# A change to a kernel

A Trainium2 kernel in Tile. Each change is traced through the code before it is run; then its result is given, and at the end why.

## The inputs

From the reference program:

~~~python
D_MODEL = 1024
BATCH = 1
SEQ = 1024
DEPTH = 1
DEC_BATCH = 1
DEC_SEQ = 32
PAST_LEN = 2048
CHUNK = 64
N_META = 16
D_CONV = 512
CONV_WIDTH = 31
N_HEADS = 8
N_KV_HEADS = 2
HEAD_DIM = 64
D_ATTN = N_HEADS * HEAD_DIM
D_KV = N_KV_HEADS * HEAD_DIM
WINDOW = 128
WIN_CHUNKS = WINDOW // CHUNK
N_BUCKETS = 32
MAX_DISTANCE = 256
D_FF = 2816
FFN_CONV_WIDTH = 3
D_IN = 2 * D_CONV + D_ATTN + 2 * D_KV
EPS = 1e-6
NEG_INF = -1e30
kernel_name = 'hymba_conformer_swa_sink_stream_step'
_drawn_inputs = setup_inputs
def setup_inputs(seed: int = 0) -> dict:
    key = jax.random.key(seed)
    ks = jax.random.split(key, 24)
    def nrm(k, shape, s):
        return jax.random.normal(k, shape, jnp.float32) * s
    win = min(WINDOW, PAST_LEN)
    return {
        'x_prompt': nrm(ks[0], (BATCH, SEQ, D_MODEL), 1.0),
        'x_sample': nrm(ks[1], (DEC_BATCH, DEC_SEQ, D_MODEL), 1.0),
        'cache_k_meta': nrm(ks[2], (DEPTH, DEC_BATCH, N_META, N_KV_HEADS, HEAD_DIM), 1.0),
        'cache_v_meta': nrm(ks[3], (DEPTH, DEC_BATCH, N_META, N_KV_HEADS, HEAD_DIM), 1.0),
        'cache_k_win': nrm(ks[4], (DEPTH, DEC_BATCH, win, N_KV_HEADS, HEAD_DIM), 1.0),
        'cache_v_win': nrm(ks[5], (DEPTH, DEC_BATCH, win, N_KV_HEADS, HEAD_DIM), 1.0),
        'state_conv_a': nrm(ks[6], (DEPTH, DEC_BATCH, CONV_WIDTH - 1, D_CONV), 0.5),
        'state_conv_ffn': nrm(ks[7], (DEPTH, DEC_BATCH, FFN_CONV_WIDTH - 1, D_FF), 0.5),
        'meta_tokens': nrm(ks[8], (N_META, D_MODEL), 1.0),
        'rel_bias_table': nrm(ks[9], (N_BUCKETS, N_HEADS), 0.5),
        'norm_mix': 1.0 + nrm(ks[10], (DEPTH, D_MODEL), 0.05),
        'w_in': nrm(ks[11], (DEPTH, D_MODEL, D_IN), D_MODEL ** -0.5),
        'conv_dw_w': nrm(ks[12], (DEPTH, CONV_WIDTH, D_CONV), CONV_WIDTH ** -0.5),
        'conv_dw_b': nrm(ks[13], (DEPTH, D_CONV), 0.01),
        'conv_ln_g': 1.0 + nrm(ks[14], (DEPTH, D_CONV), 0.05),
        'conv_ln_b': nrm(ks[15], (DEPTH, D_CONV), 0.01),
        'attn_sinks': nrm(ks[16], (DEPTH, N_HEADS), 1.0),
        'w_out': nrm(ks[17], (DEPTH, D_CONV + D_ATTN, D_MODEL), (D_CONV + D_ATTN) ** -0.5),
        'norm_ffn': 1.0 + nrm(ks[18], (DEPTH, D_MODEL), 0.05),
        'w_up': nrm(ks[19], (DEPTH, D_MODEL, 2 * D_FF), D_MODEL ** -0.5),
        'ffn_dw_w': nrm(ks[20], (DEPTH, FFN_CONV_WIDTH, D_FF), FFN_CONV_WIDTH ** -0.5),
        'ffn_dw_b': nrm(ks[21], (DEPTH, D_FF), 0.01),
        'w_down': nrm(ks[22], (DEPTH, D_FF, D_MODEL), D_FF ** -0.5),
        'norm_final': 1.0 + nrm(ks[23], (D_MODEL,), 0.05),
    }
def setup_inputs(seed=0):
    import zlib
    import numpy as np
    out = dict(_drawn_inputs(seed))
    spreads = {}
    factors = {'conv_dw_b': 6.566, 'conv_ln_b': 8.0, 'attn_sinks': 8.0, 'ffn_dw_b': 8.0}
    for name, (base, spread) in spreads.items():
        noise = np.random.default_rng([zlib.crc32(name.encode()), seed]).standard_normal(out[name].shape)
        drawn = base * np.exp(spread * noise) if base else spread * noise
        out[name] = jnp.asarray(drawn.astype(out[name].dtype))
    for name, factor in factors.items():
        out[name] = (out[name] * factor).astype(out[name].dtype)
    return out
~~~

## The kernel

This version passes the check below. Parts that the changes do not touch are left out, as marked.

~~~python
import math
from contextlib import nullcontext
import numpy as np
import concourse.bacc as bacc
import concourse.bass as bass
import concourse.tile as tile
from concourse import mybir
from concourse.bass_utils import run_bass_kernel_spmd
F32 = mybir.dt.float32
F32R = mybir.dt.float32r
AF = mybir.ActivationFunctionType
ALU = mybir.AluOpType
PSUM = bass.MemoryType.PSUM
DRAM = bass.MemoryType.DRAM
P = 128
D = 1024
KD = D // P
NMETA = 16
SEQ = 1024
NPR = NMETA + SEQ
NS = 32
T = NPR + NS
CHUNK = 64
# ... lines 24 to 27 left out
DFF = 2816
NF = DFF // P
GF = 2
NG = NF // GF
FW = 3
# ... lines 33 to 38 left out
H0 = NMETA - 4
OB = ((H0, 336 - H0), (336, 384), (720, 352))
# ... lines 41 to 44 left out
AW = (336 - H0, 384, ACCW - 720)
# ... lines 46 to 79 left out
AH = (1, 2, 1, 3, 5, 4, 5)
AG = (('00', '02'), ('h',), ('l',), ('10',), ('12',))
AT = (1, 8)
AT2 = 13
AFE = (0, 3, 18, 19)
GXW = FW - 1 + NPR + FW - 1 + NS
GOW = GXW - (FW - 1)
GS = NPR + FW - 1
MW = NMETA + 1
SEG = 3 * CHUNK
SCW = SEG + MW
KW = SEQ + MW * (-(-SEQ // SEG))
NPRE = 10
# ... lines 93 to 98 stand in the diff
SQB = ((1, 7), (2, 7), (2, 7))
SQD = ((0, 7), (2, 7), (2, 7))
RM = ((27, 31, 41), (45, 48, 53), (56, 59, 63))
VR = 16
BW = SEG + 2 * NMETA
SSW = 128 + NS + NMETA + 1
def _offsets(sizes):
    out, at = {}, 0
    for name, n in sizes:
        out[name] = (at, n)
        at += n
    return out, at
# ... lines 111 to 117 stand in the diff
        return nc.dram_tensor(name, shape, F32, kind="ExternalOutput").ap()
    xT = din("xT", P, KD, T)
    win = din("win", 14, P, KD, P)
    woa = din("woa", 8, P, 4, P)
    woc = din("woc", 8, P, 4, P)
    wup = din("wup", NF, 2, P, KD, P)
    wdn = din("wdn", KD, P, NF, P)
    prm = din("prm", P, NPRM)
    cst = din("cst", P, 4, P)
    oh = din("oh", NB, LINE)
    tab = din("tab", NB, 8)
    snk = din("snk", 8)
    g3r = din("g3r", D)
# ... lines 131 to 134 left out
    yT = dout("yT", P, KD, T - NMETA)
# ... lines 136 to 144 left out
    cfo = dout("cfo", P, NF, 4)
    with tile.TileContext(nc, schedule_with_timeline_sim=True) as tc:
        with tc.tile_pool(name="cons", bufs=1) as cp, tc.tile_pool(name="wp", bufs=2) as wp, \
                tc.tile_pool(name="xp", bufs=1) as xp, tc.tile_pool(name="dr", bufs=1, space=DRAM) as dp:
            body(nc, tc, cp, wp, xp, dp, locals())
    return nc
def body(nc, tc, cp, wp, xp, dp, io):
# ... lines 152 to 155 left out
    def pool(name, side):
        cm = tc.tile_pool(name=name, bufs=1, side=side, reuse_waits="tile")
# ... lines 158 to 160 left out
    def new(pl, name, *shape, dt=F32):
        return pl.tile([P, *shape], dt, tag=name, name=name)
# ... lines 163 to 166 left out
    stout = cp.tile([P, NF, 4], F32, tag="stout", name="stout")
    def pcol(name, i):
        o, _ = PRM[name]
# ... lines 170 to 177 left out
    rbt = new(xp, "rb", T)
# ... lines 179 to 181 left out
    for z, name, b in ((HI, "hi", 0), (HI, "hi", 2), (LO, "lo", 2), (HI, "hi", 1), (LO, "lo", 1), (LO, "lo", 0)):
        z[b] = new(ph, f"{name}{b}", KD, TB[b][1], dt=F32R)
    cC, pc = pool("acc", "left")
    acc = new(pc, "acc", NCV, ACCW)
    cG, pg = pool("glu", "left")
    glu = new(pg, "glu", NCV, EXTW)
    def flat(v):
        return v.rearrange("p a b -> p (a b)")
    def wload(src, dma_lo=False, dst=None):
        raw = wp.tile([P, 1024], F32, tag="raw", name="raw")
        nc.sync.dma_start(raw, src)
        hi, lo = dst or (wp.tile([P, 1024], F32R, tag="whi", name="whi"),
                         wp.tile([P, 1024], F32R, tag="wlo", name="wlo"))
        nc.scalar.copy(hi, raw)
        if dma_lo:
            nc.scalar.activation(lo, raw, AF.Copy, scale=-1.0)
            nc.gpsimd.dma_start(lo, raw, accum_op=ALU.add)
        else:
            nc.vector.tensor_tensor(out=lo, in0=raw, in1=hi.bitcast(F32), op=ALU.subtract)
        return hi, lo
    def wraw(src):
        raw = wp.tile([P, 1024], F32, tag="raw", name="raw")
        nc.sync.dma_start(raw, src)
        return raw
    def wsplit(raw, dst=None, dve=False):
        hi, lo = dst or (wp.tile([P, 1024], F32R, tag="whi", name="whi"),
                         wp.tile([P, 1024], F32R, tag="wlo", name="wlo"))
        nc.scalar.copy(hi, raw)
        if dve:
            nc.vector.tensor_tensor(out=lo, in0=raw, in1=hi.bitcast(F32), op=ALU.subtract)
        else:
            nc.scalar.activation(lo, raw, AF.Copy, scale=-1.0)
            nc.gpsimd.dma_start(lo, raw, accum_op=ALU.add)
        return hi, lo
    def split(hi, lo, src):
        nc.scalar.copy(hi, src)
        nc.vector.tensor_tensor(out=lo, in0=src, in1=hi.bitcast(F32), op=ALU.subtract)
    def mm3(ps, ks, whi, wlo, xhi, xlo, first=True, last=True):
# ... lines 220 to 224 left out
    def rms_steps(sums, c, div, R, root=False):
        parts = sums if isinstance(sums, list) else [sums]
        n = parts[0].shape[-1]
        subs = list(range(0, n - P, P)) + [n - P]
        ns = len(subs)
        fold = root and ns < 3
        ss = R[:, 400:400 + ns]
        v, t, r = (stat[:, c + ns * i:c + ns * i + ns] for i in range(3))
        if root:
            r = rootr[:, :ns]
        for i, at in enumerate(subs):
            for j, z in enumerate(parts):
                nc.tensor.matmul(ss[:, i:i + 1], z[:, at:at + P], ones[:, 0:1], start=j == 0, stop=j == len(parts) - 1)
        if root:
            nc.scalar.activation(r, ss, AF.Sqrt, scale=1.0 / div, bias=eps)
        nc.vector.tensor_scalar(out=v, in0=ss, scalar1=1.0 / div, scalar2=EPS, op0=ALU.mult, op1=ALU.add)
        if root:
            nc.vector.reciprocal(r, r)
        else:
            nc.gpsimd.tensor_tensor(out=r, in0=v, in1=mhalf[:, :ns], op=ALU.pow)
        nc.vector.scalar_tensor_tensor(out=t, in0=r, scalar=-0.5, in1=r, op0=ALU.mult, op1=ALU.mult)
        nc.vector.tensor_tensor(out=t, in0=t, in1=v, op=ALU.mult)
        if not fold:
            nc.vector.scalar_tensor_tensor(out=r, in0=t, scalar=1.5, in1=r, op0=ALU.add, op1=ALU.mult)
# ... lines 249 to 256 left out
        for i, at in enumerate(subs):
# ... lines 258 to 266 left out
        nc.scalar.activation(hi, x, AF.Copy, scale=g)
        nc.vector.scalar_tensor_tensor(out=lo, in0=x, scalar=g, in1=hi.bitcast(F32), op0=ALU.mult, op1=ALU.subtract)
    diag = [cp.tile([P, P], F32, tag=f"diag{i}", name=f"diag{i}") for i in range(4)]
    cPS = tc.tile_pool(name="psA", bufs=1, space=PSUM, reuse_waits="tile")
    pa = cPS.__enter__()
    spots = []
    def mmt():
        if spots:
            return pa.tile([P, 512], F32, tag=spots[-1], name=spots.pop())
        return pa.tile([P, 512], F32, tag="mm", name="mm", bufs=3)
# ... lines 277 to 283 left out
    for b, (t0, n) in enumerate(TB):
        if b == 0:
            pre = [[wp.tile([P, 1024], F32 if t == "raw" else F32R, tag=t, name=t) for t in ("raw", "whi", "wlo")]
                   for c in range(2)]
        for k in range(0, KD, 2):
            if b == 0 and k % 4 == 0:
                for c in range(2):
                    raw, hi, lo = (z[:, k * P:k * P + 512] for z in pre[c])
# ... lines 292 to 294 left out
        if b == 0:
            pre = [z[1:] for z in pre]
# ... lines 297 to 306 left out
        for _ in range(2):
# ... lines 308 to 363 left out
    def chain_taps(n):
        for _ in range(n):
# ... lines 366 to 369 left out
            at = T - (a1 - a0)
# ... lines 371 to 385 left out
        with tc.high_priority(offset=-1000000):
# ... lines 387 to 400 left out
    def bias_setup():
# ... lines 402 to 408 left out
        line = pa.tile([P, 512], F32, tag="s2", name="line", bufs=2)
# ... lines 410 to 416 left out
        t2 = acc[:, 2, 0:4 * BW]
# ... lines 418 to 422 left out
        t3 = acc[:, 3, :]
# ... lines 424 to 457 left out
        for i in range(3):
            at = i * CHUNK + NMETA
# ... lines 460 to 483 left out
    slot = [0]
# ... lines 485 to 487 left out
        ps = mmt()[:, :n]
# ... lines 489 to 498 left out
    def in_evac(c, b, ps):
# ... lines 500 to 530 left out
        else:
# ... lines 532 to 538 left out
            at = 0
            if b == 0:
                qput(qm[:, q, H0:], H0, NMETA)
                at = NMETA
# ... lines 543 to 564 left out
        while pend and pend[0][1] in ready:
# ... lines 566 to 572 left out
        for ps in in_mm(b, w, lead(c, b)):
# ... lines 574 to 587 left out
    def v_rows():
# ... lines 589 to 592 left out
        for dst, off, cs in ((va, 0, [[0]] + [range(i, min(i + 4, NCH)) for i in range(1, NCH, 4)]),
                             (vb, 128, [[1]] + [range(i, min(i + 4, NCH)) for i in range(2, NCH, 4)])):
            for cc in cs:
                vt = pa.tile([P, 512], F32, tag="s2", name="vt", bufs=2)
                for i, c in enumerate(cc):
                    at, n = window(c)
# ... lines 599 to 608 left out
        for ps in zip(*(in_mm(b, pre[c]) for c, b in step)):
# ... lines 610 to 618 left out
    raws = []
# ... lines 620 to 622 left out
    def take(dst=None, dve=False):
# ... lines 624 to 641 left out
    for _ in bias_steps:
        pass
    for _ in vr:
# ... lines 645 to 651 left out
    for f in (SEQ - 128, SEQ - 64):
        at = f + MW * (f // SEG + 1)
# ... lines 654 to 826 left out
    def after_glu():
# ... lines 828 to 835 left out
        for step in AG:
            for op in step:
                if op == "h":
                    raw = raws.pop(0)
                    hi, lo = (wp.tile([P, 1024], F32R, tag=t, name=t) for t in ("whi", "wlo"))
# ... lines 841 to 855 left out
    def ah_mm(m2, i, b):
        hi, lo = woav[m2][i]
        ps = mmt()[:, :OB[b][1]]
# ... lines 859 to 883 left out
    for _ in range(PF):
# ... lines 885 to 902 left out
        for _ in range(min(FILL[i], left)):
# ... lines 904 to 921 left out
    for _ in later:
        pass
    for _ in ahs:
# ... lines 925 to 927 left out
    def ln(b):
# ... lines 929 to 943 left out
        for p in range(1, NCV):
            nc.vector.tensor_tensor(out=zs[0], in0=zs[0], in1=zs[p], op=ALU.add)
        yield LNW[2]
        rms = rms_steps(zs[0], 27 + (b % 2) * 9, DCONV, mu)
        next(rms)
        squared.append(b)
        yield LNW[3]
        next(rms)
        yield LNW[4]
        R = next(rms)
        for p in range(NCV):
            nc.vector.tensor_tensor(out=a[p], in0=a[p], in1=R, op=ALU.mult)
        yield LNW[5]
        for p in range(NCV):
            nc.scalar.activation(a[p], a[p], AF.Silu, scale=pcol("lg", p), bias=pcol("lb", p))
        yield LNW[6]
        while not CVH:
            yield 1
        for p in range(NCV):
            with tc.high_priority(offset=-1000000) if b else nullcontext():
                for lo_, hi_, o in pieces(b, 0, SOFF, OB):
                    split(CVH[b][:, p, lo_:hi_], CVL[b][:, p, lo_:hi_], acc[:, p, o:o + hi_ - lo_])
# ... lines 966 to 969 left out
    ticks, begun, due = [0], [], []
    def tick():
        ticks[0] += 1
        for b, g in enumerate(lns):
            if len(due) == b:
                if ticks[0] < LN0 or begun and ticks[0] < begun[-1] + LNS or any(t[0] <= b for t in tapq):
                    return
                begun.append(ticks[0])
                due.append(ticks[0])
            if ticks[0] >= due[b]:
                due[b] = ticks[0] + next(g, 1000)
    whl, wres, squared, CVH, CVL = {}, [], [], [], []
    def open_cv():
# ... lines 983 to 985 left out
        for b, (t0, n) in enumerate(OB):
            CVH.append(new(pd, f"cvh{b}", 4, n, dt=F32R))
            CVL.append(new(pd, f"cvl{b}", 4, n, dt=F32R))
        for m in range(2):
            wres.append((new(pd, f"wrh{m}", 1024, dt=F32R), new(pd, f"wrl{m}", 1024, dt=F32R)))
    groups = [(m2, i, b) for m2 in range(2) for b in (1, 2) for i in range(2)]
    groups += [(2, i, b) for i in range(2) for b in range(3)] + [(3, i, b) for b in range(3) for i in range(2)]
    for g, (m2, i, b) in enumerate(groups):
        if m2 not in woav:
            woav[m2] = halves(woas.pop(0))
        for k, ps in enumerate(ah_mm(m2, i, b)):
# ... lines 997 to 1008 left out
    if not CVH:
        taps(1e9)
        while len(squared) < 3:
# ... lines 1012 to 1018 left out
    BH = new(ph, "bh", KD, T - H0, dt=F32R)
    BL = new(ph, "bl", KD, T - H0, dt=F32R)
    rbg = new(ph, "rbg", GXW)
    nc.gpsimd.memset(rbg[:, GS:GS + 2], 1.0)
    xd = dp.tile([P, KD, T - H0], F32, tag="xd", name="xd")
    yd = dp.tile([NF, P, T], F32, tag="yd", name="yd")
    yq = dp.tile([2, P, 7, 2, 4, DN], F32, tag="yq", name="yq")
    def conv_half(b, rms):
        t0, n = OB[b]
        at = t0 - H0
        for i, m in enumerate(2 * h + j for h in WOC for j in range(2)):
            hi, lo = whl[m // 2][m % 2]
            ps = mmt()[:, :n]
            for k in range(4):
                mm3(ps, [k], lambda k: hi[:, k, :], lambda k: lo[:, k, :], lambda k: CVH[b][:, k, :],
                    lambda k: CVL[b][:, k, :], k == 0, k == 3)
                tick()
            nc.vector.tensor_tensor(out=X[b][:, m, :], in0=X[b][:, m, :], in1=ps, op=ALU.add)
            sq_sum(X[b][:, m, :], rb[b][:, :n], acc[:, i % 4, t0:t0 + n], i, nc.gpsimd)
            gsplit(BH[:, m, at:at + n], BL[:, m, at:at + n], X[b][:, m, :], pcol("g2", m))
            if i % 2:
                nc.sync.dma_start(xd[:, m - 1:m + 1, at:at + n], X[b][:, m - 1:m + 1, :])
            if rms and i in RS:
                next(rms)
        for _ in rms or ():
            pass
    def rms2(b, pl, tag):
        R = pl.tile([P, 512], F32, tag=tag, name="R", bufs=2)
        rms = rms_steps(rb[b][:, :OB[b][1]], (b % 2) * 9, D, R)
        for _ in range(2):
            next(rms)
            yield
        z = next(rms)
        for lo_, hi_, o in pieces(b, FW - 1, GS, OB):
            nc.scalar.copy(rbg[:, o:o + hi_ - lo_], z[:, lo_:hi_])
        yield
    for b in range(3):
        for _ in lns[b]:
# ... lines 1057 to 1059 left out
    close(cG)
    close(cC)
    cT, pt_ = pool("t", "left")
    THI = [new(pt_, f"th{p}", 3, 4, n, dt=F32R) for p, n in enumerate(PNS)]
    TLO = [new(pt_, f"tl{p}", 3, 4, n, dt=F32R) for p, n in enumerate(PNS)]
    gx0 = new(pt_, "gx0", GXW)
    cR, pr = pool("tr", "left")
    traw = [new(pr, f"traw{i}", 3 * PNS[0]) for i in range(3)]
    hraw = [new(pr, f"hraw{i}", PNS[0]) for i in range(2)]
    t4s = [rbt[:, 0:4 * PNS[0]], new(pr, "t4", 4 * PNS[1])]
    close(cPS)
    with tc.tile_pool(name="psB", bufs=1, space=PSUM, reuse_waits="tile") as pf:
        def mmt():
# ... lines 1073 to 1079 stand in the diff
        free = []
        def hilo(hi, lo, raw):
            nc.scalar.copy(hi, raw)
            nc.vector.tensor_tensor(out=lo, in0=raw, in1=hi.bitcast(F32), op=ALU.subtract)
        def kv(z):
            return z.rearrange("p (a b) -> p a b", b=P)
        def up_src(f, u):
            return d.wup[f, u].rearrange("p a b -> p (a b)")
        def up_srcs(f):
            return up_src(f, 0), up_src(f, 1)
        class Up:
            pass
        ups = {}
# ... lines 1093 to 1122 stand in the diff
                      6: (kv(h12)[:, 4:8], kv(l12)[:, 4:8]), 7: (kv(h34)[:, 0:4], kv(l34)[:, 0:4]),
                      3: (kv(h34)[:, 4:8], kv(l34)[:, 4:8])}
            yield
        def form(q, p, n, e=0):
            a = PAT[p] - H0 + (q in (3, 4)) * PNS[p]
            if q < 5:
                k = 4 * (q in (2, 3))
                return BH[:, k:k + 4, a - e:a + n], BL[:, k:k + 4, a - e:a + n]
            return THI[p][:, q - 5, :, :n], TLO[p][:, q - 5, :, :n]
        def product(ps, q, p, key, n, first, e):
            hi, lo = ups[key].prod[q]
            xh, xl = form(q, p, n, e)
            for j in range(4):
                for w, x, i in ((hi, xh, 0), (hi, xl, 1), (lo, xh, 2)):
                    nc.tensor.matmul(ps, w[:, j, :], x[:, j, :], start=first and j + i == 0, stop=j == 3 and i == 2,
                                     skip_group_check=True)
        def x_cols(k, a, n):
            out = []
            for b, (t0, w) in enumerate(OB):
                lo_, hi_ = max(a, t0), min(a + n, t0 + w)
                if lo_ < hi_:
                    out.append((lo_ - a, hi_ - a, X[b][:, k, lo_ - t0:hi_ - t0]))
            return out
        def t_stage(p):
            n = PNS[p]
            t4 = t4s[p][:, 0:4 * n].rearrange("p (a b) -> p a b", a=4)
            def less(out, k, a, z):
                for lo_, hi_, x in x_cols(k, a, n):
                    nc.vector.scalar_tensor_tensor(out=out[:, lo_:hi_], in0=x, scalar=pcol("g2", k), in1=z[:, lo_:hi_],
                                                   op0=ALU.mult, op1=ALU.subtract)
            late = None
            for j in range(4):
                h, tr = hraw[j % 2][:, :n], traw[j % 3][:, 0:3 * n].rearrange("p (a b) -> p a b", a=3)
                hi, lo = THI[p][:, :, j, :], TLO[p][:, :, j, :]
                for lo_, hi_, x in x_cols(j, PAT[p], n):
                    nc.scalar.activation(h[:, lo_:hi_], x, AF.Copy, scale=pcol("g2", j))
                less(tr[:, 0], j, PAT[p] + n, h)
                less(tr[:, 1], 4 + j, PAT[p] + n, tr[:, 0])
                nc.vector.tensor_tensor(out=tr[:, 2], in0=tr[:, 1], in1=h, op=ALU.subtract)
                less(t4[:, j], 4 + j, PAT[p], tr[:, 1])
                nc.scalar.copy(hi, tr)
                if late:
                    nc.vector.tensor_tensor(out=late[1], in0=late[2], in1=late[0].bitcast(F32), op=ALU.subtract)
                late = hi, lo, tr
                if j == 3:
                    nc.vector.tensor_tensor(out=lo, in0=tr, in1=hi.bitcast(F32), op=ALU.subtract)
                yield
        def t4_stage(p):
            n = PNS[p]
            b = PAT[p] - H0 + n
            hilo(BH[:, 0:4, b:b + n], BL[:, 0:4, b:b + n], t4s[p][:, 0:4 * n].rearrange("p (a b) -> p a b", a=4))
# ... lines 1174 to 1181 left out
        def gate_done(f):
            G, Tm, _ = rows_of(f)
            nc.vector.tensor_tensor(out=G[:, NMETA:], in0=G[:, NMETA:], in1=rbg[:, NMETA:], op=ALU.mult)
            nc.gpsimd.tensor_copy(stout[:, f, 0:2], G[:, NPR:NPR + 2])
            nc.gpsimd.tensor_copy(stout[:, f, 2:4], G[:, GXW - 2:GXW])
            nc.vector.tensor_scalar(out=Tm[:, NMETA:], in0=G[:, NMETA:GOW], scalar1=pcol("fw", f * FW),
                                    scalar2=pcol("fb", f), op0=ALU.mult, op1=ALU.add)
            for k in range(1, FW):
                nc.vector.scalar_tensor_tensor(out=Tm[:, NMETA:], in0=G[:, NMETA + k:k + GOW],
                                               scalar=pcol("fw", f * FW + k), in1=Tm[:, NMETA:],
                                               op0=ALU.mult, op1=ALU.add)
            nc.scalar.activation(Tm[:, NMETA:], Tm[:, NMETA:], AF.Silu)
            nc.vector.tensor_tensor(out=Tm[:, NMETA:], in0=Tm[:, NMETA:], in1=rbg[:, NMETA + FW - 1:], op=ALU.mult)
        def y_done(f):
            G, Tm, Y = rows_of(f)
            tt_ = nc.vector.tensor_tensor
            tt_(out=Y[:, NMETA:NPR], in0=Y[:, NMETA:NPR], in1=Tm[:, NMETA:NPR], op=ALU.mult)
            gated[0] = tt_(out=Y[:, NPR:T], in0=Y[:, NPR:T], in1=Tm[:, GS:GOW], op=ALU.mult).ins
            if not 2 <= f < 18:
                nc.sync.dma_start(yd[f][:, NMETA:T], Y[:, NMETA:T])
                return
            c, i = divmod((f - 2) // 2, 4)
            def halves_of(z):
                z = z[:, NMETA:T].rearrange("p (a b c) -> p b a c", b=2, c=DN)
                return z[:, 0], z[:, 1]
            def put(q, z):
                nc.sync.dma_start(yq[c, :, q - 1, :, i, :], z)
            def form_row(z, at=0):
                return z[:, at:at + 2 * DN].rearrange("p (a c) -> p a c", c=DN)
            if f % 2 == 0:
                b11, b12 = halves_of(Y)
                t1 = form_row(Tm)
                tt_(out=t1, in0=b12, in1=b11, op=ALU.subtract)
                put(1, b11)
                put(5, t1)
                return
            _, Te, Ye = rows_of(f - 1)
            b12, t1 = halves_of(Ye)[1], form_row(Te)
            b21, b22 = halves_of(Y)
            t2, t4, t3 = form_row(G), form_row(G, 2 * DN), form_row(Tm)
            tt_(out=t3, in0=b22, in1=b12, op=ALU.subtract)
            tt_(out=t2, in0=b22, in1=t1, op=ALU.subtract)
            tt_(out=t4, in0=b21, in1=t2, op=ALU.subtract)
            for q, z in ((6, t2), (2, b21), (7, t3), (3, b22), (4, t4)):
                put(q, z)
        SEQ_, SEQL = (1, 5, 6, 2, 7, 3, 4), (1, 6, 7, 5, 3, 2, 4)
        FIRST = (1, 5, 2)
        BANK = {1: 0, 6: 0, 7: 0, 4: 0, 5: 1, 3: 1, 2: 2}
        OUT = {1: (0, 0), 2: (0, 0), 5: (1, 1), 6: (0, 1), 7: (1, 1), 3: (0, 1), 4: (1, 0)}
        def up_dst(f):
            G, _, Y = rows_of(f)
            def dst(row, blk, p):
                n = PNS[p]
                a = PAT[p] + blk * n
                if row:
                    return [(0, n, Y[:, a:a + n])]
                e = 0 if blk else HALO[p]
                return [(lo_, hi_, G[:, o:o + hi_ - lo_]) for lo_, hi_, o in g_pieces(a - e, n + e)]
            return dst
# ... lines 1241 to 1249 stand in the diff
                    banks[k] = mmt()[:, :ns[p] + e]
                ps = banks[k][:, banks[k].shape[-1] - ns[p] - e:]
                product(ps, q, p, key, ns[p], q in FIRST, e)
                copy = fresh and (OUT[q], p) not in begun
                begun.add((OUT[q], p))
                for lo_, hi_, z in dst(*OUT[q], p):
                    if copy:
                        nc.scalar.copy(z, ps[:, lo_:hi_])
# ... lines 1258 to 1266 stand in the diff
            y_done(f)
        region = tc.manual_schedule(engines={mybir.EngineType.PE})
        region.__enter__()
        last_rms = rms2(2, pf, "nm")
        def group(f, u, p, c, mid=None):
            e = 0 if u or c else HALO[p]
            n = PNS[p] + e
            a = PAT[p] + c * PNS[p] - e
            ps = mmt()[:, :n]
            hi, lo = ups[f, u]
            for k in range(KD):
                if mid and k == KD // 2:
                    mid()
                mm3(ps, [k], lambda k: hi[:, k, :], lambda k: lo[:, k, :], lambda k: BH[:, k, a - H0:a - H0 + n],
                    lambda k: BL[:, k, a - H0:a - H0 + n], k == 0, k == KD - 1)
            G, _, Y = rows_of(f)
            if u:
                nc.scalar.copy(Y[:, a:a + n], ps)
            else:
                for lo_, hi_, o in g_pieces(a, n):
                    nc.scalar.copy(G[:, o:o + hi_ - lo_], ps[:, lo_:hi_])
# ... lines 1288 to 1292 left out
        def rms_step():
            with tc.high_priority():
                next(last_rms)
        for i in range(4):
# ... lines 1297 to 1299 left out
            next(t0s)
        w_plain(1, 0, *plain[:2])
        for i in range(4):
            group(0, 1, i // 2, i % 2)
            if i == 0:
                with tc.high_priority():
                    next(last_rms)
                gate_done(0)
            if i == 1:
                next(t1s)
        w_plain(1, 1, *plain[2:])
        next(t1s)
        y_done(0)
        gate_start(1)
        for i, (u, p, c) in enumerate(((0, 1, 0), (0, 1, 1), (0, 0, 0), (1, 1, 0), (1, 1, 1), (0, 0, 1), (1, 0, 0), (1, 0, 1))):
            group(1, u, p, c)
            if i in (0, 2):
                next(t1s)
            if i == 4:
                t4_stage(1)
                close(cR)
# ... lines 1321 to 1326 stand in the diff
                next(forms)
            if i > 4:
                next(forms)
            if i == 5:
                gate_done(1)
        t4_stage(0)
        for _ in forms:
            pass
        y_done(1)
        ny = T - NMETA
        def row(q, p):
            a = (q - 5) * 4 * PNS[p]
            return [flat(z[p].rearrange("p a b c -> p (a b) c"))[:, a:a + ny] for z in (THI, TLO)]
        arow = row(7, 0), row(7, 1)
        crow = row(5, 0), row(5, 1), row(6, 0), row(6, 1)
        late = [rbt[:, 0:ny], gx0[:, 0:ny], rbg[:, 0:ny]]
        class Feed:
# ... lines 1344 to 1346 left out
            def fill(self):
                while self.jobs and self.stages:
                    dst, src, view = self.jobs.pop(0)
                    z = self.stages.pop(0)
                    raw = view(z)
                    nc.sync.dma_start(raw, src)
                    self.ready.append((dst, raw, z))
            def take(self, keep=True):
                dst, raw, z = self.ready.pop(0)
                hilo(*dst, raw)
# ... lines 1357 to 1359 left out
        def f_job(c, q, p):
            return (form(q, p, DN), yq[c, :, q - 1, p], lambda z: z[:, 0:4 * DN].rearrange("p (a b) -> p a b", b=DN))
        def y_job(dst, f, a=0, n=T - NMETA):
            return [z[:, a:a + n] for z in dst], yd[f][:, NMETA + a:NMETA + a + n], lambda z: z[:, 0:n]
        def w_job(dst, i, k, f0, f1):
            return (dst, d.wdn[i * k:i * k + k, :, f0:f1, :].rearrange("m p a b -> p m (a b)"),
# ... lines 1366 to 1370 left out
        def fraw():
            return wp.tile([P, 1024], F32, tag="raw", name="raw")
        def d_mm(ps, w, rows, t0, n):
            at = t0 - NMETA
            mm3(ps, range(len(rows)), lambda k: w[0][:, k * P:k * P + P], lambda k: w[1][:, k * P:k * P + P],
                lambda k: rows[k][0][:, at:at + n], lambda k: rows[k][1][:, at:at + n])
        pairs = [(q, p) for q in SEQ_ for p in range(2)]
        def dn_forms(c, mp):
            src = [d.wdn[2 * mp + i, :, 8 * c + 2:8 * c + 10, :].rearrange("p a b -> p (a b)") for i in range(2)]
            g, u = fraw(), fraw()
            return w_forms(("d", c, mp), src, (g, u[:, 0:512], u[:, 512:]))
        def run(gen, forms, hook=None, at=(1, 3, 5, 7, 9, 11, 13)):
            for i, (q, p) in enumerate(gen):
                for _ in range(at.count(i) if forms else 0):
                    next(forms, None)
                if hook:
                    hook(q, p)
# ... lines 1388 to 1395 stand in the diff
        feeda = Feed([y_job(arow[0], 0), w_job(wa[1], 1, 4, 0, 2), y_job(arow[1], 1, 0, ny // 2),
                      y_job(arow[1], 1, ny // 2, ny // 2)], [x1a, x1b, x1c, x2c])
        feed = Feed([f_job(0, q, p) for q in (1, 6, 5, 2, 4) for p in range(2)], [])
        first = []
        def first_hook(q, p):
            if q == 7:
                if p == 0:
                    feeda.take(keep=False)
                    feeda.jobs.append(w_job(wa[0], 0, 4, 0, 2))
                    feeda.stages.append(x1a)
                    feeda.ready.append(feeda.ready.pop(0))
                    feeda.fill()
                else:
                    feeda.take(keep=False)
                    feeda.take(keep=False)
            if q == 5 and p:
                first.append(dn_forms(*STEPS[0]))
                next(first[0])
            if q == 3:
                if p:
                    feeda.take(keep=False)
                    feed.stages += [x1b, x2b, rbt]
                    feed.fill()
            if q == 2 and p:
                feeda.take(keep=False)
                feed.stages += [x1a, x2a]
                feed.fill()
        run(up_strassen(NF - 1, [(q, p) for q in SEQL for p in range(2)]), None, first_hook)
        TAKES = {0: 2, 1: 1, 3: 1, 4: 1, 12: 1, 15: 1, 17: 1, 19: 1, 21: 1}
        for i, (m, b) in enumerate([(m, b) for m in range(KD - 1, -1, -1) for b in (1, 2)] +
                                   [(m, 0) for m in range(KD - 1, -1, -1)]):
            for _ in range(TAKES.get(i, 0)):
                with tc.issue_after(copied if i > 9 else summed[0]) if i > 9 or i == 0 else nullcontext():
                    feed.take(keep=i >= 9)
                if i == 3:
                    feed.stages += late
                    feed.fill()
            t0, n = YB[b]
            ps = mmt()[:, :n]
            d_mm(ps, [z[:, m % 4] for z in wa[m // 4]], arow, t0, n)
            copied = nc.scalar.copy(X[b][:, m, t0 - OB[b][0]:], ps).ins
            if i % 2 and i > 5:
                with tc.issue_after(gated[0]):
                    next(first[0], None)
        feed = Feed([f_job(0, q, p) for q in (7, 3) for p in range(2)], late)
        for _ in range(4):
            feed.take()
        def xd_add(mp):
            for b, (t0, n) in enumerate(YB):
                z = nc.gpsimd.dma_start(X[b][:, 2 * mp:2 * mp + 2, t0 - OB[b][0]:],
                                        xd[:, 2 * mp:2 * mp + 2, t0 - H0:t0 - H0 + n], accum_op=ALU.add)
            return z.ins
        wend = []
        def wend_job(i):
            hi, lo = (free.pop(0).rearrange("p (a b) -> p a b", a=2) for _ in range(2))
            wend.append((hi, lo))
            return w_job((hi, lo), i, 2, 18, 22)
# ... lines 1453 to 1459 left out
        for i, (c, mp) in enumerate(STEPS):
            hook = None
            if i == 3:
                feed = Feed([f_job(1, q, p) for q, p in pairs], late)
                hook = lambda q, p: feed.take()
            elif i == 7:
                feed = Feed([y_job(crow[k], 18 + k) for k in range(4)], late)
                wfeed = Feed([], [fraw(), fraw()])
                hook = last_hook
            run(strassen(("d", c, mp), pairs, dn_dst(mp), (DN, DN), fresh=False),
                dn_forms(*STEPS[i + 1]) if i < 7 else None, hook)
# ... lines 1471 to 1477 left out
        def final(pos, parts):
            t0, n = ENDS[pos]
            rms = rms_steps(parts, (pos % 2) * 12, D, pf.tile([P, 512], F32, tag="nm", name="R", bufs=2), True)
            for _ in range(2):
                next(rms)
                yield
            R = next(rms)
            yield
            w = 2
            for k in range(KD):
                for lo_, hi_, x in x_cols(k, t0, n):
                    nc.vector.scalar_tensor_tensor(out=x, in0=x, scalar=pcol("g3", k), in1=R[:, lo_:hi_],
                                                   op0=ALU.mult, op1=ALU.mult)
                if (k + 1) % w == 0:
                    for lo_, hi_, x in x_cols(slice(k + 1 - w, k + 1), t0, n):
                        nc.sync.dma_start(d.yT[:, k + 1 - w:k + 1, t0 - NMETA + lo_:t0 - NMETA + hi_], x)
# ... lines 1494 to 1499 left out
        def turned(i, m):
            nc.scalar.copy(xts[i][:, (m - 3) * P:(m + 1) * P], tbank[0])
        def turn(i, m, out=True):
            if m % 4 == 0:
                tbank[0] = mmt()
            at = NMETA + i * P - H0
            nc.tensor.transpose(tbank[0][:, m % 4 * P:m % 4 * P + P], X[0][:, m, at:at + P], ident)
# ... lines 1507 to 1511 left out
        for pos, (t0, n) in enumerate(ENDS):
            scrs = [z[:, i:i + n] for z in (rbg, gx0)[:2 - pos] for i in range(0, GXW - n + 1, n)]
            last = pos + 1 == len(ENDS)
            for m in range(KD):
                ps = mmt()[:, :n]
                d_mm(ps, [z[:, m % 2] for z in wend[m // 2]], crow, t0, n)
                if pos and FS <= m < FS + 3:
                    next(fin, None)
# ... lines 1520 to 1522 left out
                for lo_, hi_, x in x_cols(m, t0, n):
                    nc.vector.tensor_tensor(out=x, in0=x, in1=ps[:, lo_:hi_], op=ALU.add)
                    nc.scalar.activation(to[:, lo_:hi_], x, AF.Square)
                if 0 < m < KD - last:
                    nc.gpsimd.tensor_tensor(out=parts[0], in0=parts[0], in1=to, op=ALU.add)
                elif m:
# ... lines 1529 to 1531 left out
                if pos and m >= FS + 3:
                    next(fin, None)
            for _ in fin or ():
                pass
            fin = final(pos, parts)
        def settle(t):
            yt, ts = yts[t], stat[:, 27 + 9 * t:36 + 9 * t]
            v, r, w, u = ts[:, 6:7], ts[:, 7:8], ts[:, 8:9], ts[:, 4:5]
            nc.scalar.activation(r, ts[:, 3:4], AF.Sqrt, scale=1.0 / D, bias=ts[:, 5:6])
            nc.vector.scalar_tensor_tensor(out=v, in0=ts[:, 3:4], scalar=1.0 / D, in1=ts[:, 5:6], op0=ALU.mult,
                                           op1=ALU.add)
# ... lines 1543 to 1545 left out
            nc.vector.tensor_scalar(out=u, in0=w, scalar1=r, scalar2=1.5, op0=ALU.mult, op1=ALU.add)
            if t + 1 < NTOK:
                nc.vector.tensor_tensor(out=r, in0=r, in1=u, op=ALU.mult)
                yield
                nc.scalar.activation(yt, yt, AF.Copy, scale=r)
                nc.sync.dma_start(d.yk[t], yt)
            else:
                nc.scalar.activation(yt[:, SPL:], yt[:, SPL:], AF.Copy, scale=r)
# ... lines 1554 to 1560 left out
        for t in range(NTOK):
            at = t * P
            xt, yt, ts = xts[t], yts[t], stat[:, 27 + 9 * t:36 + 9 * t]
            for i in range(4):
                ps = mmt()[:, :2 * P].rearrange("p (a b) -> p a b", a=2)
                for k in range(4):
                    xh, xl = (z[:, at:at + P] for z in crow[k])
# ... lines 1568 to 1598 left out
        for _ in done:
            pass
        for _ in fin:
# ... lines 1602 to 1682 left out
~~~

## The check

Each version is built for the chip and then run in the instruction-level simulator with its race detector on. The run must end, and the outputs must be finite and agree with the reference within bounds. A version can fail by a data race, a semaphore race, a deadlock, NaN or inf, wrong values, a read of memory that it has not written, or a refusal by the build. The simulator fills memory that was never written with NaN and refuses most reads of bytes that still belong to an earlier tile. Tile gives a tile its slot at its first write; tiles of one tag take their slots in the order in which the code first writes them, while other ready work may be reordered; a deadlock over slots is found when the kernel is built.

## Change 1, to the kernel above

~~~diff
--- before.py
+++ after.py
@@ -93,6 +93,12 @@
 PNS = (264, 264)
 PAT = (NMETA, NMETA + 2 * 264)
 HALO = (NMETA - H0, 0)
+L2F, L2E = 4, 20
+L2N = PNS[0] + HALO[0]
+XAT = {2: ((1, 0), (2, 0), (2, 1), (4, 0)), 3: ((1, 0), (1, 1), (2, 1))}
+L2SEQ = (1, 5, 6, 2, 3, 7, 4)
+L2AT = {"even": (1, 3, 5, 8, 10, 14, 16), "odd": (1, 3, 4, 5, 6, 7, 8, 9, 10, 11), "in": (2, 4, 5, 8, 9, 10, 11, 12, 12, 13),
+        "out": (1, 3, 5, 6, 7, 9, 10)}
 DN = 264
 FORD = (0, 1, *range(2, 10, 2), *range(3, 10, 2), *range(10, 18, 2), *range(11, 18, 2), 18, 19, 20, 21)
 NSUM = 1
@@ -111,7 +117,7 @@
 PRM, NPRM = _offsets([("g1", KD), ("g2", KD), ("g3", KD), ("cw", NCV * CW), ("cb", NCV), ("lg", NCV),
                       ("lb", NCV), ("fw", NF * FW), ("fb", NF), ("fst", NF * (FW - 1))])
 def build():
-    nc = bacc.Bacc("TRN2", target_bir_lowering=False, num_devices=1)
+    nc = bacc.Bacc("TRN2", target_bir_lowering=False, num_devices=1, dynamic_dma_scratch_size=4096)
     def din(name, *shape):
         return nc.dram_tensor(name, shape, F32, kind="ExternalInput").ap()
     def dout(name, *shape):
@@ -1073,7 +1079,7 @@
             return pf.tile([P, 512], F32, tag="mm", name="mm", bufs=6)
         xf = [flat(x) for x in X]
         rows0, rows1 = (gx0, xf[0][:, 0:GOW], xf[0][:, GOW:GOW + T]), (xf[2][:, 0:GXW], xf[2][:, GXW:GXW + GOW], rbt)
-        raws = xf[1][:, 1056:2080], xf[2][:, 2150:2662], xf[1][:, 2112:2624]
+        raws = xf[1][:, 1072:2096], xf[2][:, 2150:2662], xf[1][:, 2112:2624]
         fst = prm[:, PRM["fst"][0]:PRM["fst"][0] + NF * 2].rearrange("p (a b) -> p a b", a=NF)
         def rows_of(f):
             return rows1 if f > 1 and f % 2 == 0 else rows0
@@ -1093,30 +1099,70 @@
         def w_plain(f, u, hi, lo):
             hilo(hi, lo, wraw(up_src(f, u)))
             ups[f, u] = kv(hi), kv(lo)
+        def w_part(hi, lo, raw):
+            nc.scalar.copy(hi, raw)
+            nc.scalar.activation(lo, raw, AF.Copy, scale=-1.0)
+            nc.gpsimd.dma_start(lo, raw, accum_op=ALU.add)
+        l2q, l2r, l2s = (xf[1][:, i:i + n] for i, n in ((0, 512), (512, 512), (2624, 256)))
+        l2w = []
+        def w_level2(g):
+            while len(l2w) < 3:
+                l2w.append(free.pop(0))
+            tt_ = nc.vector.tensor_tensor
+            z = l2w[2]
+            hilo(z[:, 0:512], z[:, 512:1024], g)
+            tt_(out=l2q[:, 0:256], in0=g[:, 0:256], in1=l2r[:, 0:256], op=ALU.subtract)
+            tt_(out=l2r[:, 0:256], in0=l2r[:, 0:256], in1=l2r[:, 256:512], op=ALU.add)
+            tt_(out=l2q[:, 256:512], in0=l2r[:, 0:256], in1=g[:, 0:256], op=ALU.subtract)
+            tt_(out=l2s, in0=g[:, 256:512], in1=l2q[:, 256:512], op=ALU.subtract)
         def w_forms(key, src, raws):
             w = ups[key] = Up()
             g, a, b = raws
             A, B = slice(0, 512), slice(512, 1024)
             for z, y in ((b, src[1][:, B]), (a, src[1][:, A]), (g, src[0])):
                 nc.sync.dma_start(z, y)
+            if isinstance(key, int) and key % 2 == 0 and L2F <= key < L2E:
+                nc.sync.dma_start(l2r, up_src(key + 1, 0)[:, B])
             yield
-            a22, hg, lg, h12, l12, h34, l34 = (free.pop(0) for _ in range(7))
+            two = isinstance(key, int) and L2F <= key < L2E
+            if key == L2E:
+                free[:] = l2w + free[2:4] + [free[1], free[0]] + free[4:]
+            a22, hg, lg, h12, l12, h34, l34 = (None if two and i == 2 else free.pop(0) for i in range(7))
             tt_ = nc.vector.tensor_tensor
             hilo(a22[:, A], a22[:, B], b)
             tt_(out=b, in0=a, in1=b, op=ALU.add)
             tt_(out=a, in0=g[:, A], in1=a, op=ALU.subtract)
             yield
-            hilo(hg, lg, g)
+            if two:
+                w_part(hg[:, A], hg[:, B], g[:, A])
+            else:
+                hilo(hg, lg, g)
             yield
+            if two and key % 2 == 0:
+                w_level2(g[:, B])
+                yield
             hilo(h12[:, A], l12[:, A], b)
             tt_(out=b, in0=b, in1=g[:, A], op=ALU.subtract)
             yield
             hilo(h12[:, B], l12[:, B], b)
             tt_(out=g[:, B], in0=g[:, B], in1=b, op=ALU.subtract)
             yield
+            if two and key % 2 == 0:
+                w_part(l2w[0][:, A], l2w[0][:, B], l2r)
+                yield
+                w_part(l2w[1][:, A], l2w[1][:, B], l2q)
+                yield
             hilo(h34[:, A], l34[:, A], a)
             yield
             hilo(h34[:, B], l34[:, B], g[:, B])
+            if two:
+                free.extend((hg, h12, l12, h34, l34, a22))
+                k, h = kv(hg), kv(a22)
+                h12, l12, h34, l34 = (kv(z) for z in (h12, l12, h34, l34))
+                w.prod = {1: (k[:, 0:4], k[:, 4:8]), 4: (h[:, 0:4], h[:, 4:8]), 5: (h12[:, 0:4], l12[:, 0:4]),
+                          6: (h12[:, 4:8], l12[:, 4:8]), 7: (h34[:, 0:4], l34[:, 0:4]), 3: (h34[:, 4:8], l34[:, 4:8])}
+                yield
+                return
             free.extend((h34, l34, hg, lg, a22) if key == NF - 1 else (h12, l12, hg, lg, h34, l34, a22))
             w.prod = {1: (kv(hg)[:, 0:4], kv(lg)[:, 0:4]), 2: (kv(hg)[:, 4:8], kv(lg)[:, 4:8]),
                       4: (kv(a22)[:, 0:4], kv(a22)[:, 4:8]), 5: (kv(h12)[:, 0:4], kv(l12)[:, 0:4]),
@@ -1241,9 +1287,13 @@
         def dn_dst(mp):
             return lambda row, blk, p: x_cols(2 * mp + row, NMETA + (2 * p + blk) * DN, DN)
         summed, gated = [None], [None]
-        def strassen(key, steps, dst, ns, halo=(0, 0), fresh=True):
-            banks, begun = {}, set()
+        def strassen(key, steps, dst, ns, halo=(0, 0), fresh=True, pre=(), inner=None):
+            banks, begun = {}, set(pre)
             for q, p in steps:
+                if q == "L":
+                    next(inner)
+                    yield q, p
+                    continue
                 k = p, BANK[q]
                 e = halo[p] if q in (1, 2) else 0
                 if q in FIRST:
@@ -1258,9 +1308,75 @@
                     else:
                         summed[0] = nc.vector.tensor_tensor(out=z, in0=z, in1=ps[:, lo_:hi_], op=ALU.add).ins
                 yield q, p
+        def l2_blocks(Z, k):
+            return Z[:, k:8:2, 0:2 * 2 * PNS[0]].rearrange("p k (b n) -> p k b n", n=2 * PNS[0])[:, :, :, 0:L2N]
+        def x_level2():
+            w = L2N
+            st = xf[1][:, 0:4 * w].rearrange("p (k b n) -> p k b n", k=2, b=2)
+            b11, b12, b21, b22 = st[:, 0, 0], st[:, 0, 1], st[:, 1, 0], st[:, 1, 1]
+            tt_ = nc.vector.tensor_tensor
+            e = HALO[0]
+            for r in range(2):
+                nc.sync.dma_start(st, l2_blocks(BH, 4 + r).bitcast(F32))
+                nc.gpsimd.dma_start(st, l2_blocks(BL, 4 + r).bitcast(F32), accum_op=ALU.add)
+                yield
+                h = b12[:, 0:e]
+                tt_(out=h, in0=h, in1=b22[:, 0:e], op=ALU.add)
+                tt_(out=h, in0=h, in1=b21[:, 0:e], op=ALU.subtract)
+                tt_(out=h, in0=h, in1=b11[:, 0:e], op=ALU.add)
+                tt_(out=b12, in0=b12, in1=b11, op=ALU.subtract)
+                tt_(out=b22, in0=b22, in1=b12, op=ALU.subtract)
+                tt_(out=b11, in0=b22, in1=b11, op=ALU.subtract)
+                w_part(XH[:, 0:2, r, :], XL[:, 0:2, r, :], st[:, 0])
+                w_part(XH[:, 2, r, :], XL[:, 2, r, :], b22)
+                yield
+                tt_(out=l2t[r], in0=b21, in1=b22, op=ALU.subtract)
+                yield
+            a = PAT[1] - H0
+            for r in range(2):
+                hilo(BH[:, 4 + r, a:a + PNS[1]], BL[:, 4 + r, a:a + PNS[1]], l2t[r][:, e:])
+            yield
+        l2t = xf[1][:, 2624:2624 + L2N], xf[0][:, GOW + T:GOW + T + L2N]
+        def level2(f):
+            a22, s32, a12 = (kv(z) for z in l2w)
+            w = {1: (a12[:, 0:2], a12[:, 4:6]), 2: (a12[:, 2:4], a12[:, 6:8]), 3: (a12[:, 0:2], a12[:, 4:6]),
+                 4: (a22[:, 2:4], a22[:, 6:8]), 5: (a22[:, 0:2], a22[:, 4:6]), 6: (s32[:, 2:4], s32[:, 6:8]),
+                 7: (s32[:, 0:2], s32[:, 4:6])}
+            at = 0, PAT[1] - H0 - HALO[0]
+            def xs(q):
+                if q < 5:
+                    k, a = 4 + 2 * (q in (2, 3)), at[q > 2]
+                    return [z[:, k:k + 2, a:a + L2N] for z in (BH, BL)]
+                return [z[:, {7: 0, 5: 1, 6: 2}[q]] for z in (XH, XL)]
+            banks = {}
+            dsts = up_dst(f), up_dst(f + 1)
+            for q in L2SEQ:
+                if q == 6:
+                    hilo(l2w[2][:, 0:256], l2w[2][:, 512:768], l2s)
+                if q == 2:
+                    banks[2] = pf.tile([P, 512], F32, tag="nm", name="R", bufs=2)
+                elif q in FIRST:
+                    banks[BANK[q]] = mmt()
+                ps = banks[BANK[q]][:, 0:L2N]
+                hi, lo = w[q]
+                xh, xl = xs(q)
+                for j in range(2):
+                    for z, x, i in ((hi, xh, 0), (hi, xl, 1), (lo, xh, 2)):
+                        nc.tensor.matmul(ps, z[:, j, :], x[:, j, :], start=q in FIRST and j + i == 0,
+                                         stop=j == 1 and i == 2, skip_group_check=True)
+                row, p = OUT[q]
+                ps = ps[:, L2N - PNS[p] - HALO[p]:]
+                for lo_, hi_, z in dsts[row](0, 0, p):
+                    if q in (4, 5):
+                        nc.scalar.copy(z, ps[:, lo_:hi_])
+                    else:
+                        nc.vector.tensor_tensor(out=z, in0=z, in1=ps[:, lo_:hi_], op=ALU.add)
+                yield
         def up_strassen(f, steps):
             gate_start(f)
-            for q, p in strassen(f, steps, up_dst(f), PNS, HALO):
+            two = L2F <= f < L2E
+            pre = [((0, 0), p) for p in range(2)] if two and f % 2 else ()
+            for q, p in strassen(f, steps, up_dst(f), PNS, HALO, True, pre, level2(f) if two and not f % 2 else None):
                 if (q, p) == (3 if f < NF - 1 else 2, 1):
                     gate_done(f)
                 yield q, p
@@ -1321,6 +1437,7 @@
                 cR, pr = pool("sl", "left")
                 sl = new(pr, "sl", 4 * (T - NMETA), dt=F32R)
                 sl = [sl[:, i * 1024:i * 1024 + 1024] for i in range(4)]
+                XH, XL = (new(pr, z, 3, 2, L2N, dt=F32R) for z in ("xh", "xl"))
                 rawr = [wp.tile([P, 1024], F32R, tag="raw", name="rawr") for _ in range(2)]
                 free += sl[:3] + rawr + sl[3:] + plain
                 forms = w_forms(2, up_srcs(2), raws)
@@ -1388,8 +1505,26 @@
             for _ in forms or ():
                 pass
         STEPS = [(c, mp) for c in range(2) for mp in (3, 2, 1, 0)]
+        even = [z for z in pairs if z[0] != 2]
+        for i in (4, 6, 8, 10, 12, 14, 16):
+            even.insert(i, ("L", 0))
+        even[16], even[17] = even[17], even[16]
+        odd = [z for z in pairs if z[0] != 2]
+        forms2 = x_level2()
         for f in range(2, NF - 1):
-            run(up_strassen(f, pairs), w_forms(f + 1, up_srcs(f + 1), raws))
+            kind = "even" if f % 2 == 0 else "odd"
+            steps = even if f % 2 == 0 else odd
+            hook = None
+            if not L2F <= f < L2E:
+                steps = pairs
+            if f < L2F:
+                hook = lambda q, p: next(forms2, None) if (q, p) in XAT[f] else None
+            at = (1, 3, 5, 7, 9, 11, 13)
+            if f + 1 == L2F:
+                at = L2AT["in"]
+            elif L2F <= f < L2E:
+                at = L2AT["out" if f + 1 == L2E else kind]
+            run(up_strassen(f, steps), w_forms(f + 1, up_srcs(f + 1), raws), hook, at)
         wa = [form(3, p, 2 * P) for p in range(2)]
         x1a, x1b, x1c, x2a, x2b, x2c = (z[:, i:i + n] for z, i, n in (
             (xf[1], 0, ny), (xf[1], ny, ny), (xf[1], 2 * ny, ny // 2), (xf[2], 0, ny), (xf[2], ny, ny), (xf[2], 2150, ny // 2)))
~~~

### Trace

1. Hunks in order.
 - Constants: L2F=4, L2E=20, L2N=264+4=268, and the tables XAT, L2SEQ and L2AT.
 - `Bacc` gains `dynamic_dma_scratch_size=4096`.
 - `raws[0]` moves to xf[1][1072:2096].
 - New `w_part`, `l2q/l2r/l2s` in xf[1], and `w_level2`. `w_forms` changes its pops from `free`, its yields, and `w.prod` for keys 4..19.
 - `strassen` gains "L" steps, `pre` and `inner`.
 - New `x_level2` (writes XH, XL, and BH rows 4 and 5) and `level2` (two "mm" banks, one "nm" bank).
 - `up_strassen` passes `pre` and `inner`.
 - XH and XL are allocated in pool "sl".
 - The f loop gets new step lists, hook and `at`.

2. Do the scratch regions in X overlap? xf[1] has 8*384=3072 columns: st 0:1072, raws 1072:2096 and 2112:2624, l2t[0] 2624:2892, l2s 2624:2880. xf[0] has 2592, and l2t[1] is 2146:2414. In time, `x_level2` has 7 yields, met by 4 hooks at f=2 and 3 at f=3. Its last use of st is after (1,1) of f=3, index 1. The l2r load comes at index 2. The l2t read comes at index 7 and the l2s write at index 8. These are ordered in the code, and Tile tracks them.

3. Is the algebra of `level2` right? a11,a12 are g[:,B]; a21,a22 are l2r. S1=a21+a22, S2=S1-a11, S3=a11-a21, S4=a12-S2. For x: T1=b12-b11, T2=b22-T1, T3=T2-b11 as `tt_(out=b11, in0=b22, in1=b11, ...)` stands, but T3 should be b22-b12=T2-b11; it agrees. T4=b21-T2. XH slots 0,1,2 hold T3,T1,T2, and xs maps 7,5,6 to them. Bank 0 runs M1, +M6, +M7, +M4; bank 1 runs M5, +M3. C11=M1+M2, C12=(M1+M6)+(M5+M3), C22=M5+(M1+M6+M7), C21=bank 0 at the end. Correct. The halo `h` makes T4's first four columns equal b12's, which is what BH 528:532 still holds.

4. Are row writes started properly? In the even list the first "L" is index 4, after (1,0) and (1,1) have copied row f. Row f+1 is first copied by q=5 and q=4, and `pre` makes odd f add into (0,0). L products 1,5,6,2,3,7,4 fall at 4,6,8,10,12,14,17. Row f's last one (q=3) is at 12, before `gate_done` after (3,1) at 15. `gate_start` is left out, so whether its bytes are disjoint from the early writes is not settled.

5. PSUM: an even f opens four first-level banks plus two for L, which equals bufs=6, and the seventh tile reuses one whose last use is already issued. The third L bank takes tag "nm". No cycle over slots is seen. Each group has its own bank, so one group's start flag cannot clear another's bits, which the Trainium skill's PSUM page warns about.

6. Space: XH and XL take 2*3*2*268*4=12864 bytes; the smaller scratch gives back 12288 if the default is 16 KiB. The total cannot be formed. Nor does the Trainium skill say how many descriptors 4 KiB of scratch holds for the accumulating GpSimd DMAs, though its hang page lists descriptor overflow of that carveout as a hang cause. Left as a risk.

7. Weight buffers in `free`. Start: [sl0,sl1,sl2,r0,r1,sl3,p0,p1,p2,p3]. Key 2 pops seven and extends with h12,l12,hg,lg,h34,l34,a22, giving [p1,p2,p3,r0,r1,sl1,sl2,sl3,p0,sl0]. Key 3: a22=p1, hg=p2, lg=p3, h12=r0, l12=r1, h34=sl1, l34=sl2; free becomes [sl3,p0,sl0,r0,r1,p2,p3,sl1,sl2,p1]. Key 4 pops six: sl3,p0,sl0,r0,r1,p2. Then `l2w.append(free.pop(0))` takes p3,sl1,sl2. So `z = l2w[2]` is sl2, which is key 3's l34.

8. When does `hilo(z[:, 0:512], z[:, 512:1024], g)` run? For f=3, `at` is L2AT["in"]=(2,4,5,8,...). The fourth next runs `w_level2` after index 8. With `pairs` from SEQ_=(1,5,6,2,7,3,4), index 8 is (7,0). Products (7,1), (3,0) and (3,1) at 9, 10, 11 still read `7: (kv(h34)[:, 0:4], kv(l34)[:, 0:4])` and the upper half for 3. Their low part sl2 by then holds A12 of f=4 in hi and lo. Tile keeps the code order of these conflicting accesses, so the matmuls wait for the new bytes and read them. No race arises; gate and value rows of f=3 come out wrong. The other l2w writes are late enough: p3 at 11 (products 1 and 2 ended at 7), sl1 at 12 (product 3 ended at 11).

9. Steady state: key 5's h12, l12, h34, l34 reuse key 4's of the same role. Even f writes them at 8, 10, 14, 16, after products 5 (3), 6 (7), 7 (11), 3 (15). Odd f writes at 6, 7, 10, 11 after 3, 5, 7, 9. The key 20 shuffle gives l2w to a22, hg, lg after level2(18) is over. These hold.

10. Who reads BH rows 4 and 5 after `hilo(BH[:, 4 + r, a:a + PNS[1]], ...)` puts level-two T4 at columns 532:796? For f=4..19 only `level2` q=4 wants them, and first-level q=2 is dropped. But f=20 gets `steps = pairs` since `not L2F <= f < L2E`, and f=21 runs SEQL, which contains 2. There form(2,1) has k=4, a=532, so `BH[:, 4:8, 532:796]` reads T4 for k=4,5 where the columns of the input scaled by `g2` belong. No printed line writes the original rows back. Gate channels of f=20 and 21 are wrong for tokens 544 to 807, 264 of them, by an error of the size of the data.

11. Legality: `w_part` uses the accumulate on GpSimd, which the Trainium skill's DMA page allows only there; the fp32 bitcasts keep it from being a cast. Vector operands are all SBUF or one PSUM input. Every new buffer is written before its first read, so no NaN source is seen.

12. Weighing: two faults are certain on every schedule, steps 8 and 10, and both give finite wrong numbers in y. A space refusal or a descriptor hang from the smaller scratch would be met earlier but rests on totals not shown. The forecast is that the version builds, runs to its end and disagrees with the reference.

Verdict before the run: it gives wrong values (chance of passing: 5 in 100).

### Result

The version deadlocked.

~~~text
DeadlockException: Deadlock detected!
Tile raw_8789 (needed by I-8793, InstDMACopy from kernel.py::1123) is waiting for a slot of tag 'raw' (without tag= or offset=, a tile's tag is its name) of pool 'wp' (bufs=2); all of that tag's slots are held by raw_8790, rawr_4148.
If the tiles on a line above must be live at the same time, raise bufs= for their tag or give some of them another tag.
  line 1806, in kernel: r = run_bass_kernel_spmd(build(), [ins], core_ids=[0]).results[0]
  line 152, in build: with tile.TileContext(nc, schedule_with_timeline_sim=True) as tc:
~~~

## Trying a fix

The message says that raw_8789, written at line 1123, wants a 'raw' slot, and that raw_8790 and rawr_4148 hold both. These are likely `g, u = fraw(), fraw()` of `dn_forms`; u is loaded first. Key 21 returns all its buffers except `h12, l12`, so both rawr tiles must be those. Following step 7's list, skipping `lg` makes key 4 take sl0, r0 as h12, l12 and r1 as h34. The L2E shuffle keeps `free[2:4]`, so key 21 drops sl0 and r0 and returns r1 as a22. Later down forms use r1, yet g waits for its slot. A repair can put r0, r1 at positions 2 and 3 before key 4 pops, which the shuffle expects. The same buffer order causes step 8's fault; reversing l2w cures it. Step 10's overwritten columns are reloaded from `xd`.

~~~diff
--- before.py
+++ after.py
@@ -1108,5 +1108,5 @@
         def w_level2(g):
             while len(l2w) < 3:
-                l2w.append(free.pop(0))
+                l2w.insert(0, free.pop(0))
             tt_ = nc.vector.tensor_tensor
             z = l2w[2]
@@ -1126,4 +1126,6 @@
             yield
             two = isinstance(key, int) and L2F <= key < L2E
+            if key == L2F:
+                free[2:5] = [free[3], free[4], free[2]]
             if key == L2E:
                 free[:] = l2w + free[2:4] + [free[1], free[0]] + free[4:]
@@ -1518,4 +1520,10 @@
             if not L2F <= f < L2E:
                 steps = pairs
+            if f == L2E - 1:
+                a0 = PAT[1] - H0
+                back = xf[1][:, 0:2 * PNS[1]].rearrange("p (a b) -> p a b", a=2)
+                nc.sync.dma_start(back, xd[:, 4:6, a0:a0 + PNS[1]])
+                for r in range(2):
+                    gsplit(BH[:, 4 + r, a0:a0 + PNS[1]], BL[:, 4 + r, a0:a0 + PNS[1]], back[:, r], pcol("g2", 4 + r))
             if f < L2F:
                 hook = lambda q, p: next(forms2, None) if (q, p) in XAT[f] else None
~~~

Keys 4 to 21 now hold r0, r1 as h12, l12, so key 21 drops both and their last reads precede the down loads. In f=3 the level-two pair written after index 8 is p3, whose products ended at 7; sl2 and sl1 are written after 11 and 12. The reload uses columns 0:528 of xf[1], idle by f=19, and restores rows 4 and 5 before f=20. Remaining risks are the left-out `gate_start`, the likely signature of `gsplit`, and the smaller DMA scratch. A pass is more likely than not. Chance of passing: 77 in 100.

The patched version was refused by the build.

~~~text
ValueError: Unable to balance aps with more than 3 dims for APs x1_2298 and bh_3135 with shapes [128, 4, 1, 268] and [128, 2, 2, 268]; aps [[3072, 128], [268, 4], [1, 1], [1, 268]] and [[8480, 128], [2120, 2], [528, 2], [1, 268]]
  Generated at kernel.py:1322
  line 1814, in kernel: r = run_bass_kernel_spmd(build(), [ins], core_ids=[0]).results[0]
  line 152, in build: with tile.TileContext(nc, schedule_with_timeline_sim=True) as tc:
~~~

### A second try, on top of the first

The slot deadlock no longer shows; the build now refuses something that it hid, so the first try's cause stands as far as shown. The message is about one DMA at line 1322, `nc.sync.dma_start(st, l2_blocks(BH, 4 + r).bitcast(F32))`. Its source has four dims: 128 partitions, 2 rows at step 2120, 2 blocks at step 528, and 268 elements. The step between rows is not twice 528, so rows and blocks do not merge, while st is dense and shows as 4 runs of 268. The limit named is 3 dims. The accumulating GpSimd load from `BL` on the next line has the same shape. A repair must drop one dim from each: two DMAs, one per row index i, each of 128 by 2 by 268. The other DMAs of the change, the first try's reload included, have at most three dims.

~~~diff
--- before.py
+++ after.py
@@ -1320,6 +1320,7 @@
             e = HALO[0]
             for r in range(2):
-                nc.sync.dma_start(st, l2_blocks(BH, 4 + r).bitcast(F32))
-                nc.gpsimd.dma_start(st, l2_blocks(BL, 4 + r).bitcast(F32), accum_op=ALU.add)
+                for i in range(2):
+                    nc.sync.dma_start(st[:, i], l2_blocks(BH, 4 + r)[:, i].bitcast(F32))
+                    nc.gpsimd.dma_start(st[:, i], l2_blocks(BL, 4 + r)[:, i].bitcast(F32), accum_op=ALU.add)
                 yield
                 h = b12[:, 0:e]
~~~

Each load now names 128 partitions, 2 blocks at step 528 and 268 elements, within three dims on both sides. Together the two halves fill all 1072 columns of st, and each accumulate follows its own plain load on the same bytes, which Tile orders. The number of yields stays seven. Remaining risks are another lowering limit not yet reached, the small DMA scratch, `gate_start` and the numerical bound with a second level. A pass is somewhat likely. Chance of passing: 75 in 100.

The patched version passed the check.

The run confirms that the build ends and the outputs agree; the patched version was not run on a chip. The patch cures both refusals and keeps the second level whole, at the cost of a reload through `xd` before f=19 and twice as many loads in `x_level2`. `l2_blocks` could instead return one row at a time. The reversed `l2w` and the reload were never tested alone. That u and g are the message's tiles is inferred: line 1123 is the load `nc.sync.dma_start(z, y)` in `w_forms`, and of its printed callers only `dn_forms` hands it tiles of tag 'raw'. The body of `gate_start` is left out, so for it only the pass speaks.

## Why change 1 failed

A tile asking for a slot when all of its tag's slots are held waits for the last use of a holder, so if the remaining uses of every holder can only come after the asking tile's write, they close a cycle. The message shows that all the slots are held, and the check's text says that such a deadlock is found when the kernel is built; the rest of this rule is inferred. Before the change, seven pops met seven returns, so r0 and r1 stayed h12 and l12 up to the key that drops them. With one pop fewer from key 4 on, r1 moved to h34, came back into `free` at key 21 and was still to be used by a later down form, so its slot was not free when g asked for it.

The second refusal has its own rule, from its message: a load whose two sides cannot be balanced within three dims is not built. A stepped row index and a stepped block index, over partitions and columns, make four.

On a chip. The build stops while the instructions are being ordered, so no program exists and nothing reaches a chip.

The trace in hindsight. Step 9 stopped short, though what it says of write and read times holds. It passed the shuffle `free[:] = l2w + free[2:4] + [free[1], free[0]] + free[4:]` with "These hold", having asked only whether level2(18) was over. It did not ask which buffers also held slots of tag 'raw'. Step 7 already labelled r0 and r1. Carrying its list to key 21 and comparing h12, l12 with what `key == NF - 1` leaves out would have shown r1 surviving. Step 5 looked for a slot cycle in PSUM only, and step 12 therefore forecast a build that completes.

Step 11 checked engines and dtypes but never counted the dims of the loads in `x_level2`, which the second run refused. It also has a slip that did no harm: `w_part` has no bitcast, and its accumulate from a float32 source into a float32r tile such as `XL` is a cast, which is legal because GpSimd issues it.

Steps 8 and 10 recount as real faults, though no run showed either. The patched version has neither: p3 replaces sl2 as `l2w[2]`, and the overwritten columns of BH and BL are rebuilt from `xd` before f=20 reads them.

To carry over. When a change alters how many buffers a rotating free list gives out, follow tiles that borrow another tag's slots by name to the point where they are meant to leave the list, and check that the next tiles of that tag can get every slot they need. For each new DMA, also count the dims left after merging on both sides.
